# A change to a kernel

A Trainium2 kernel in Tile. Each change is traced through the code before it is run; then its result is given, and at the end why.

## The inputs

From the reference program:

~~~python
D_MODEL = 1024
BATCH = 1
SEQ = 1024
DEPTH = 1
GRID_W = 64
HEAD_DIM = 64
D_MIX = D_MODEL
A_HEADS = 8
A_KV_HEADS = 2
B_HEADS = 8
A_WIDTH = A_HEADS * HEAD_DIM
A_KV_WIDTH = A_KV_HEADS * HEAD_DIM
B_WIDTH = B_HEADS * HEAD_DIM
SPLITS = (A_WIDTH, A_KV_WIDTH, A_KV_WIDTH, A_WIDTH, B_WIDTH, B_WIDTH, B_WIDTH, B_WIDTH)
D_IN = sum(SPLITS)
Q_BLOCK = 128
AXIS_DIM = HEAD_DIM // 2
ROPE_PAIRS = AXIS_DIM // 2
ROPE_THETA = 10000.0
NA_KH = 8
NA_KW = 16
NA_COL_BLOCK = 16
NA_BAND = NA_COL_BLOCK + NA_KW
EPS = 1e-6
kernel_name = "hymba_gqa_axialrope_natten_encoder"
_drawn_inputs = setup_inputs
def setup_inputs(seed: int = 0) -> dict:
    key = jax.random.key(seed)
    ks = jax.random.split(key, 9)
    x = jax.random.normal(ks[0], (BATCH, SEQ, D_MODEL), jnp.float32)
    norm_gain = 1.0 + 0.02 * jax.random.normal(ks[1], (DEPTH, D_MODEL), jnp.float32)
    w_in = jax.random.normal(ks[2], (DEPTH, D_MODEL, D_IN), jnp.float32) * D_MODEL ** -0.5
    q_norm_a = 1.0 + 0.02 * jax.random.normal(ks[3], (DEPTH, HEAD_DIM), jnp.float32)
    k_norm_a = 1.0 + 0.02 * jax.random.normal(ks[4], (DEPTH, HEAD_DIM), jnp.float32)
    na_rpb = 0.02 * jax.random.normal(ks[5], (DEPTH, B_HEADS, 2 * NA_KH - 1, 2 * NA_KW - 1), jnp.float32)
    w_out = jax.random.normal(ks[6], (DEPTH, D_MIX, D_MODEL), jnp.float32) * D_MIX ** -0.5
    final_norm_gain = 1.0 + 0.02 * jax.random.normal(ks[7], (D_MODEL,), jnp.float32)
    return {"x": x, "norm_gain": norm_gain, "w_in": w_in, "q_norm_a": q_norm_a,
            "k_norm_a": k_norm_a, "na_rpb": na_rpb, "w_out": w_out,
            "final_norm_gain": final_norm_gain}
def setup_inputs(seed=0):
    import zlib
    import numpy as np
    out = dict(_drawn_inputs(seed))
    spreads = {}
    factors = {'norm_gain': 8.0,
     'q_norm_a': 8.0,
     'k_norm_a': 8.0,
     'na_rpb': 34.614,
     'final_norm_gain': 8.194}
    for name, (base, spread) in spreads.items():
        noise = np.random.default_rng([zlib.crc32(name.encode()), seed]).standard_normal(out[name].shape)
        drawn = base * np.exp(spread * noise) if base else spread * noise
        out[name] = __import__('jax').numpy.asarray(drawn.astype(out[name].dtype))
    for name, factor in factors.items():
        out[name] = (out[name] * factor).astype(out[name].dtype)
    return out
~~~

## The kernel

This version passes the check below. Parts that the changes do not touch are left out, as marked.

~~~python
from contextlib import ExitStack
import numpy as np
import concourse.bass as bass
import concourse.tile as tile
from concourse import mybir
from concourse._compat import with_exitstack
F32 = mybir.dt.float32
F16 = mybir.dt.float16
BF16 = mybir.dt.bfloat16
AF = mybir.ActivationFunctionType
OP = mybir.AluOpType
AX = mybir.AxisListType
PSUM = bass.MemoryType.PSUM
P = 128
KC = 8
NU = 8
GC = 256
# ... lines 18 to 34 stand in the diff
         "p32": (AREA + 14464, 1536, 2)}
BIAS = {(0, 0): ("ar", 18432), (0, 1): ("rq", 8320), (1, 0): 0, (1, 1): 1}
KVA, QA, QB, KB, VB, GA, GB = 0, 1, 3, 5, 7, 11, 9
ROW0 = [min(max(r - 4, 0), 8) for r in range(16)]
class Flow:
    def __init__(self):
        self.slot = 0
# ... lines 42 to 49 stand in the diff
    def add(self, *gens):
        self.queue += gens
    def fill(self, n):
        self.credit += n
        while self.credit >= 1.0 and self.queue:
            try:
                next(self.queue[0])
                self.credit -= 1.0
            except StopIteration:
                self.queue.pop(0)
# ... lines 60 to 71 stand in the diff
            last()
        self.run("end")
        self.slot += 1
@with_exitstack
def kernel_body(ctx: ExitStack, tc: tile.TileContext, x: bass.AP, w: bass.AP, wo: bass.AP,
                              gain_in: bass.AP, gain_out: bass.AP, qk_gain: bass.AP, rpb: bass.AP,
                              rope: bass.AP, colmask: bass.AP, headmask: bass.AP, out: bass.AP):
    nc = tc.nc
    act, dve, pool, pe, sp = nc.scalar, nc.vector, nc.gpsimd, nc.tensor, nc.sync
    one = ctx.enter_context(tc.tile_pool(name="one", bufs=1))
    wraw = ctx.enter_context(tc.tile_pool(name="wraw", bufs=2))
    whl = ctx.enter_context(tc.tile_pool(name="whl", bufs=2))
    tiny = ctx.enter_context(tc.tile_pool(name="tiny", bufs=8))
    ps_s = ctx.enter_context(tc.tile_pool(name="ps_s", bufs=2, space=PSUM))
    ps_v = ctx.enter_context(tc.tile_pool(name="ps_v", bufs=2, space=PSUM))
# ... lines 87 to 98 stand in the diff
        t = store[:, off // 4:off // 4 + int(np.prod(shape)) * n // 4]
        t = t if n == 4 else t.bitcast(dt)
        if len(shape) == 1:
            return t
        names = "abcdef"[:len(shape)]
        return t.rearrange(f"p ({' '.join(names)}) -> p {' '.join(names)}", **dict(zip(names, shape)))
    def area(off, shape, dt):
        return carve(ar, off + 16384, shape, dt)
    turn = {}
    def slot(kind, shape, dt):
        off, size, n = SLOTS[kind]
        k = turn[kind] = turn.get(kind, -1) + 1
        off += k % n * size
        return area(off, shape[1:], dt) if off < AREA else carve(rq, off - AREA, shape[1:], dt)
    def w4(i, shape, dt, name):
        return carve(ar, i * 4096, shape[1:], dt)
    def r6(i, shape, dt, name):
        if i >= 2:
            return carve(rq, (i - 2) * 6144, shape[1:], dt)
        return one.tile(shape, dt, tag=f"r{i}", name=name)
    def tn(name, n=1, tag="t"):
        return tiny.tile([P, n], F32, tag=tag, name=name)
    raw, wp, late, x2 = {}, {}, {}, {}
    def load_w(g):
        raw[g] = wraw.tile([P, KC, GC], F32, tag="raw", name=f"raw{g}")
# ... lines 124 to 129 stand in the diff
    gain = ps_s.tile([P, 1024], F32, tag="s", name="gain_p")
    dve.memset(ones, 1.0)
    mh = one.tile([P, NU], F32, name="mh")
    pool.memset(mh, -0.5)
    qkg = one.tile([P, 4, D], F32, name="qkg")
    def load_x(u):
        xts.append(w4(u % NX, [P, 1024], F32, f"x{u}"))
        (act if u == 0 else sp).dma_start(xts[u], rows_of(x, u, 1024, 0, 1024))
    sp.dma_start(grow, dap(gain_in, 0, [[1024, 1], [1, 1024]]))
    load_x(0)
    for c in range(2):
        cs = slice(c * 512, (c + 1) * 512)
        pe.matmul(gain[:, cs], ones, grow[:, cs], start=True, stop=True)
    raw[0] = wraw.tile([P, KC, GC], F32, tag="raw", name="raw0")
# ... lines 144 to 146 left out
    raw[1] = wraw.tile([P, KC, GC], F32, tag="raw", name="raw1")
# ... lines 148 to 152 left out
    S_, RC, EC = 0, 17, 34
    GX, GXI, GQ, GK, SCA = 51, 52, 53, 54, 55
    SCB, NSB, FB, VF = 56, 58, 60, 62
    G2 = 70
    NSA, SHA = 80, 81
    def col(i, n=1):
        return sm[:, i:i + n]
# ... lines 160 to 163 left out
    tabs = one.tile([P, 4, NU, D], F32, tag="klo", name="tabs")
# ... lines 165 to 168 left out
    def tables():
        for k, dst in ((0, GQ), (2, GK)):
            dve.tensor_reduce(out=col(dst), in_=qkg[:, k, :], axis=AX.X, op=OP.max, apply_absolute_value=True)
            dve.tensor_scalar(col(dst), col(dst), 1e-30, 2.0 ** -12, op0=OP.max, op1=OP.mult)
        dve.tensor_tensor(col(SCA), col(GQ), col(GK), op=OP.mult)
        dve.tensor_scalar(col(SCA), col(SCA), 0.125, None, op0=OP.mult)
        dve.tensor_scalar(col(NSA), col(SCA), -1.0, None, op0=OP.mult)
        dve.tensor_scalar(col(SHA), col(SCA), 1e-30, -1.0 / LN_P, op0=OP.max, op1=OP.mult)
        dve.reciprocal(col(SHA), col(SHA))
        for dst in (GQ, GK):
            dve.reciprocal(col(dst), col(dst))
        for k in range(4):
            dve.tensor_scalar(qkg[:, k, :], qkg[:, k, :], col(GQ if k < 2 else GK), None, op0=OP.mult)
    def scale_tab(k):
        pool.tensor_tensor(tabs[:, k], tabs[:, k % 2], qkg[:, k:k + 1, :].to_broadcast([P, NU, D]), op=OP.mult)
# ... lines 184 to 190 stand in the diff
            act.activation(junk, xts[u], AF.Square, accum_out=xr[u][:, :1])
        else:
            dve.tensor_tensor_reduce(out=junk, in0=xts[u], in1=xts[u], scale=1.0, scalar=0.0, op0=OP.mult,
                                     op1=OP.add, accum_out=xr[u][:, :1])
    def x_rs(u):
        t = xr[u]
        dve.tensor_scalar(t[:, :1], t[:, :1], 1.0 / 1024, EPS, op0=OP.mult, op1=OP.add)
        pool.tensor_tensor(t[:, 1:], t[:, :1], mh[:, :1], op=OP.pow)
        pool.tensor_tensor(t[:, 1:], t[:, 1:], col(GX), op=OP.mult)
    def x_y(u):
        dve.scalar_tensor_tensor(xts[u], xts[u], xr[u][:, 1:], gain, op0=OP.mult, op1=OP.mult)
        act.activation(xhl[u][:, 0], xts[u], AF.Copy)
        x_t(u, 0)
    def x_lo(u, e):
        e.tensor_tensor(xhl[u][:, 1], xts[u], xhl[u][:, 0], op=OP.subtract)
        x_t(u, 1)
    def x_t(u, i):
        sp.dma_start_transpose(hT[i][:, :, u * P:(u + 1) * P], xhl[u][:, i])
    ahead = []
# ... lines 210 to 216 stand in the diff
            if g == 15:
# ... lines 218 to 238 stand in the diff
            act.activation(wp[g][0][:, s], raw[g][:, s], AF.Copy, scale=col(S_ + g))
    def prep_d(g):
        ready.add(g)
        n = KC if g == 0 else KC // 2
        for i in range(0, KC, n):
            s = slice(i, i + n)
# ... lines 245 to 256 stand in the diff
            dve.tensor_scalar(col(RC + g), col(RC + g), col(GXI), None, op0=OP.mult)
        if g in (KVA, QA, QA + 1):
            t = col(EC + g)
            dve.reciprocal(t, col(RC + g))
            dve.tensor_tensor(t, t, t, op=OP.mult)
            dve.tensor_scalar(t, t, EPS, None, op0=OP.mult)
        if g >= GB and g < 13:
            dve.tensor_scalar(col(G2 + g - GB), col(RC + g), 0.5, None, op0=OP.mult)
        if g == KB + 1:
            fin_scales()
# ... lines 267 to 283 stand in the diff
            t = col(SCB + hh)
            dve.tensor_tensor(t, col(RC + QB + hh), col(RC + KB + hh), op=OP.mult)
            dve.tensor_scalar(t, t, 2.0 ** 28 / 8, None, op0=OP.mult)
            dve.tensor_scalar(col(NSB + hh), t, -1.0, None, op0=OP.mult)
        dve.reciprocal(col(FB, 2), col(SCB, 2))
    def vfac():
        for hh in range(2):
            t = tn(f"vf{hh}", 1, "ws")
            dve.tensor_tensor(t, col(RC + VB + hh), col(G2 + hh), op=OP.mult)
            dve.tensor_scalar(col(VF + 4 * hh, 4), t.to_broadcast([P, 4]), 2.0 ** 14, None, op0=OP.mult)
    def chunks(ops, n, then=None):
        for i in range(0, len(ops), n):
            for o in ops[i:i + n]:
                pe.matmul(*o[0], **o[1])
            if i + n >= len(ops):
                (then or sums_now)()
            elif 2 * i + 2 * n == len(ops) == 24 and n == 3:
# ... lines 301 to 308 stand in the diff
            seq = [(k, a, b) for a, b in ((0, hi), (1, hi), (0, lo)) for k in range(KC)]
        else:
            seq = [(k, a, b) for k in range(KC) for a, b in trips]
        for i in range(2):
            ops = [((pt[:, i], lhs(a, k, 2 * up + i), b[:, k]), dict(start=n == 0, stop=n == 23))
                   for n, (k, a, b) in enumerate(seq)]
            yield from chunks(ops, 6, (lambda: evac(pt)) if i else None)
    def from_h(a, k, u):
# ... lines 317 to 322 stand in the diff
    qTa = [carve(rq, 8192 * i, [NU, 4, P], F16) for i in range(2)]
    klo1 = carve(rq, 16384, [NU, P], F16)
    def norm_rope(g, up, src, nh, kq, done):
        n = 2 * nh
        s3 = src.rearrange("p a (h d) -> p a h d", d=D)
        if g == KVA:
            both = slot("both", [P, 2, 2, nh, D], F32)
        else:
            both = w4((0, 1, 8, 9)[up] if g == QA + 1 else 4 + up, [P, 2, 2, nh, D], F32, f"qn{g}_{up}")
        qn, t2 = both[:, 0], both[:, 1]
        sq = t2
        t = tiny.tile([P, 2, NU], F32, tag="t8", bufs=4, name=f"nt{g}_{up}")
        def a():
            act.activation(qn, s3, AF.Copy)
            act.activation(sq, s3, AF.Square)
# ... lines 338 to 356 left out
    def qa_gen(hh, up):
        def evac(pt):
# ... lines 359 to 363 left out
                at(2, "mid", lambda: dve.tensor_tensor(stg[:, :, :, b:b + D], q, stg[:, :, :, a:a + D], op=OP.subtract))
# ... lines 365 to 370 left out
    def kva_gen(up):
        def evac(pt):
# ... lines 373 to 381 left out
            def fin(k):
                def hi():
                    act.activation(stg[:, :, :2, :D], k, AF.Copy)
                    act.activation(stg[:, :, :2, D:], k, AF.Copy)
                at(2, "pre", hi)
                def lo():
                    for h, to in ((0, stg[:, :, 2]), (1, stg_l)):
                        dve.tensor_tensor(to.rearrange("p i (e d) -> p i e d", d=D),
                                          k[:, :, h, None, :].to_broadcast([P, 2, 2, D]),
                                          stg[:, :, h].rearrange("p i (e d) -> p i e d", d=D), op=OP.subtract)
# ... lines 392 to 399 left out
    qTb = [[one.tile([P, 4, 4, P], F16, tag=f"q{i}{R}", name=f"qTb{i}{R}") for R in range(2)] for i in range(2)]
    khh = one.tile([P, NH, 1024], F16, tag="khh", name="khh")
    def qb_gen(hh, up):
        def evac(pt):
            stg = slot("stg", [P, 2, 2, 2, 2, D], F16)
            p4 = pt.rearrange("p a (h e d) -> p a h e d", e=2, d=D)
            def hi():
                for e in range(2):
                    act.activation(stg[:, :, :, e, e, :], p4[:, :, :, e, :], AF.Copy, scale=2.0 ** -14)
            def lo():
                for e in range(2):
                    for i in range(2):
                        dve.scalar_tensor_tensor(stg[:, i, :, e, 1 - e, :], p4[:, i, :, e, :], 2.0 ** -14,
                                                 stg[:, i, :, e, e, :], op0=OP.mult, op1=OP.subtract)
# ... lines 414 to 421 stand in the diff
        if "klo" not in late:
            late["klo"] = one.tile([P, 4, 1024], F16, tag="klo", name="klo")
        klo = late["klo"]
        hi, lo = wp[KB + hh]
        pt = proj_tile(f"kb{hh}_{pr}_{R}").rearrange("p a b -> p (a b)")
        ops = []
        for k in range(KC):
            for a, b in ((0, hi), (1, hi), (0, lo)):
                ops.append(((pt, b[:, k, pr * P:(pr + 1) * P], hT[a][:, k, R * 512:(R + 1) * 512]),
                            dict(start=len(ops) == 0, stop=len(ops) == 23)))
        def evac():
            if R == 0:
                khs[0] = slot("stg", [P, 1024], F16)
# ... lines 435 to 443 stand in the diff
                        for half in range(2):
                            sp.dma_start(khh[half * D:(half + 1) * D, 2 * pp + e], kt[e * D:(e + 1) * D])
                at(1, "post", cp)
        yield from chunks(ops, 3, evac)
    vb = [carve(rq, 0, [NU, 4, 2 * D + 2], F16), area(VB1, [NU, 4, 2 * D + 2], F16)]
    def vb_gen(hh, up):
        def evac(pt):
# ... lines 451 to 478 stand in the diff
    def group(g, gens):
        def first(gen):
            prep(g + 1)
            yield from gen
        return [first(gens[0]) if g < 16 else gens[0], *gens[1:]]
    pv, sums, pts, hls = {}, {}, {}, {}
    def a_qk(i, hh, u, h):
        s = ps_s.tile([P, 1024], F32, tag="s", name=f"s{hh}_{u}_{h}")
# ... lines 487 to 491 left out
                      start=False, stop=True)
        nm = tn(f"nm{hh}_{u}_{h}")
        o = 4096 * (i % RING)
        hl, p32 = carve(ar, o, [2, 1024], F16), carve(ar, o + 2048, [1024], F32)
# ... lines 496 to 502 stand in the diff
        dve.tensor_tensor(hl[:, 1], p32, hl[:, 0], op=OP.subtract)
        if i % 4 == 3:
            pt = one.tile([P, 16, P], F16, tag="gain", name=f"pt{hh}_{u}_{h}")
        else:
            pt = carve(ar, 4096 * RING + 2048 + 4096 * (i % 4), [16, P], F16)
        sp.dma_start_transpose(pt, hl.rearrange("p a b -> p (a b)"))
        pts[hh, u, h] = pt
    def a_pv(i, hh, u, h):
        if h == 0:
            pv[hh, u] = ps_v.tile([P, 512], F32, tag="pv", name=f"pv{hh}_{u}")[:, :4 * (D + 1)].rearrange("p (h d) -> p h d", h=4)
        o = pv[hh, u][:, h]
        pt = pts.pop((hh, u, h))
        for kt in range(8):
            pe.matmul(o, pt[:, kt], va[:, kt, hh, v_hi], start=kt == 0, stop=False)
            pe.matmul(o[:, :D], pt[:, kt], va[:, kt, hh, v_lo], start=False, stop=False)
            pe.matmul(o, pt[:, 8 + kt], va[:, kt, hh, v_hi], start=False, stop=kt == 7)
        if h == 3:
            def evac():
                sm4 = tn(f"sum{hh}_{u}", 4, "sum")
                dve.reciprocal(sm4, pv[hh, u][:, :, D])
# ... lines 523 to 541 stand in the diff
    banks = []
    def bank(kind):
        if not banks:
            two = [ps_s.tile([P, 2, 512], F32, tag="s", name=f"sb{i}") for i in range(2)]
            banks.extend(t[:, i] for t in two for i in range(2))
            banks.extend(ps_v.tile([P, 512], F32, tag="pv", name=f"pvb{i}") for i in range(2))
        k = turn[kind] = turn.get(kind, -1) + 1
        return banks[k % 3 if kind == "sb" else 3 + k % 3]
    def b_qk(i, u, h):
        hh, h4i = divmod(h, 4)
        a, n = keys(u)
        w = n * P
        ks = slice(a * P, a * P + w)
        s = bank("sb")[:, :w]
        q = qTb[hh][u // 4][:, u % 4, h4i]
        r0 = (h % 2) * D
        pe.matmul(s, q, khh[:, h, ks], start=True, stop=False)
# ... lines 559 to 564 stand in the diff
                                 op0=OP.add, op1=OP.max, accum_out=mx)
        dve.tensor_scalar(mx, mx, col(NSB + hh), LN_P, op0=OP.mult, op1=OP.add)
        act.activation(p32, t, AF.Exp, bias=mx, scale=col(SCB + hh))
        act.activation(hl[:, 0], t, AF.Exp, bias=mx, scale=col(SCB + hh))
        hls["b", u, h] = (hl, p32)
    def b_lo(i, u, h):
        hl, t = hls.pop(("b", u, h))
        dve.tensor_tensor(hl[:, 1], t, hl[:, 0], op=OP.subtract)
        pt = slot("ptb", [P, 2 * keys(u)[1], P], F16)
        sp.dma_start_transpose(pt, hl.rearrange("p a b -> p (a b)"))
        pts["b", u, h] = pt
    def b_pv(i, u, h):
        hh = h // 4
# ... lines 578 to 581 left out
        pt = pts.pop(("b", u, h))
# ... lines 583 to 586 left out
        if h % 4 == 3:
            def evac():
                assert (u // 2, hh * GC) in ready
                s4 = tn(f"sumb{u}_{hh}", 4, "sumb")
                dve.reciprocal(s4, pv["b", u, hh][:, :, D])
                dve.tensor_tensor(s4, s4, col(VF + 4 * hh, 4), op=OP.mult)
                ot = slot("ob", [P, 4, D], F32)
                dve.tensor_tensor(ot, pv["b", u, hh][:, :, :D], s4[:, :, None].to_broadcast([P, 4, D]), op=OP.mult)
# ... lines 595 to 622 stand in the diff
            sp.dma_start_transpose(mT[u][k], osp[u][k])
    def alloc_x2():
        c = one.tile([P, 4, 1024], F32, tag="hT1", name="x2b")
        for u in range(4):
            x2[u] = c[:, u]
        load_x2(0)
        load_x2(1)
    def more_x2():
        for u in (2, 3):
            pool.tensor_copy(x2[u][:, :1], x2[1][:, :1])
            load_x2(u)
    def load_x2(u):
        pool.dma_start(x2[u], rows_of(x, u, 1024, 0, 1024))
    def out_gen(jobs, done=()):
        pt = proj_tile(f"po{jobs[0][0]}_{jobs[0][1]}")
        rw = tn(f"rw{jobs[0][0]}_{jobs[0][1]}", 2, "rw")
        def add():
            for i, (u, g) in enumerate(jobs):
# ... lines 641 to 656 stand in the diff
                               for n, (l, r) in enumerate(seq)], 6, then if i == len(jobs) - 1 else None)
    fts = {}
    def fin_a(u, h):
        if h == 0:
# ... lines 661 to 666 stand in the diff
        dve.tensor_scalar(t[:, 2:3], t[:, 2:3], 1.0 / 1024, EPS, op0=OP.mult, op1=OP.add)
# ... lines 668 to 674 stand in the diff
    with tc.manual_schedule(engines={act.engine, dve.engine, pool.engine, sp.engine}):
        x_sq(0, act)
        scale_gain()
        prep_a(0)
# ... lines 679 to 684 left out
        prep_c(0)
# ... lines 686 to 730 left out
    prep_e(1)
# ... lines 732 to 735 left out
    load_w(2)
    gate[3] = 5
    x_lo(7, dve)
    load_w(3)
    for p in range(11):
        fl.step(PAIR)
    fl.add(*group(3, [qb_gen(0, up) for up in UP]))
    fl.add(*group(4, [qb_gen(1, up) for up in UP]))
# ... lines 744 to 776 stand in the diff
    fl.add(*group(10, [g_gen(10, up, mixB, slice(GC, 512), True) for up in UP]))
# ... lines 778 to 791 stand in the diff
        return out_gen([(u, 13), (u, 14)], [(u, 0)]), *last
    def hooks2(i):
# ... lines 794 to 811 stand in the diff
    for _ in range(3):
        fl.step(0)
def _columns():
    perm = np.array([a * 32 + h * 16 + i for h in range(2) for a in range(2) for i in range(16)])
# ... lines 816 to 856 left out
def kernel(**inputs):
# ... lines 858 to 864 left out
    for name in _INS:
        a = np.ascontiguousarray(laid[name])
        arrays[f"in_{name}_dram"] = a
        args.append(nc.dram_tensor(f"in_{name}_dram", a.shape, _mybir.dt.from_np(a.dtype), kind="ExternalInput").ap())
    for i, (shape, dtype) in enumerate(_OUTS):
        dt = _mybir.dt.from_np(np.dtype(dtype))
        args.append(nc.dram_tensor(f"out_{i}_dram", shape, dt, kind="ExternalOutput").ap())
# ... lines 872 to 876 left out
~~~

## The check

Each version is built for the chip and then run in the instruction-level simulator with its race detector on. The run must end, and the outputs must be finite and agree with the reference within bounds. A version can fail by a data race, a semaphore race, a deadlock, NaN or inf, wrong values, a read of memory that it has not written, or a refusal by the build. The simulator fills memory that was never written with NaN and refuses most reads of bytes that still belong to an earlier tile. Tile gives a tile its slot at its first write; tiles of one tag take their slots in the order in which the code first writes them, while other ready work may be reordered; a deadlock over slots is found when the kernel is built.

## Change 1, to the kernel above

~~~diff
--- before.py
+++ after.py
@@ -18,17 +18,19 @@
 NH = 8
 D = 64
 NX = 4
+BASE_A, BASE_B = (1.8, 2.4, 2.7), (0.8, 1.5, 1.55)
+HAND = 6
 SKEW_A, SKEW_B = 4, 5
 FILL_A = [(4, 4.2), (7, 3.4)]
 FILL_A_END = 3
-FILL_B = [(12, 3.4), (24, 3), (2, 2.5)]
-FILL_B_END = 3
-SPLIT_AT = (26, 27, 29, 31, 39, 55, 56)
-PREP = {2: 4, 3: 0, 4: 2, 12: 0, 13: 0}
+FILL_B = [(13, 3.25), (12, 2.95), (22, 3.45)]
+FILL_B_END = 3.2
+SPLIT_AT = (22, 24, 27, 31, 39, 47, 55)
+PREP = {2: 4, 3: 0, 4: 2}
 NEG = -1.0e38
 EPS = 1e-6
 LN_P = 14.0 * float(np.log(2.0))
-AREA = 34816
+AREA, MIX = 34816, 51328
 RING, VB1 = 5, 24576
 SLOTS = {"both": (16384, 2048, 4), "qc": (24576, 2048, 2), "stg1": (28672, 2048, 3), "stg": (18432, 2048, 3),
          "t": (0, 1536, 5), "ptb": (7680, 1536, 5), "ob": (15360, 1024, 1), "th": (16384, 16512, 2), "y": (16384, 2048, 1),
@@ -42,8 +44,38 @@
         self.due = {}
         self.queue = []
         self.credit = 0.0
+        self.jobs = []
+        self.base = None
+        self.budget = {}
+        self.left = {}
     def at(self, delay, pos, fn, *a):
         self.due.setdefault((self.slot + delay, pos), []).append((fn, a))
+    def job(self, eng, cost, fn, *a, delay=1, late=1, key=None):
+        self.jobs.append((late, self.slot + delay, self.number(), eng, cost, fn, a, key))
+    def need(self, key, done):
+        while not done():
+            j = min((j for j in self.jobs if j[7] == key), key=lambda j: j[2])
+            self.jobs.remove(j)
+            self.left[j[3]] = self.left.get(j[3], 0.0) - j[4]
+            j[5](*j[6])
+    def number(self):
+        self.count = getattr(self, "count", 0) + 1
+        return self.count
+    def urgent(self):
+        for j in sorted((j for j in self.jobs if j[0] == 0), key=lambda j: j[2]):
+            self.jobs.remove(j)
+            j[5](*j[6])
+    def work(self, eng):
+        b = self.budget.get(eng)
+        self.left[eng] = 1e9 if b is None else min(self.left.get(eng, 0.0), 0.5 * b) + b
+        while True:
+            due = sorted(j for j in self.jobs if j[3] == eng and j[1] <= self.slot and (j[0] == 0 or j[4] / 2 < self.left[eng]))
+            if not due:
+                return
+            j = due[0]
+            self.jobs.remove(j)
+            self.left[eng] -= j[4]
+            j[5](*j[6])
     def run(self, pos):
         for fn, a in self.due.pop((self.slot, pos), []):
             fn(*a)
@@ -60,12 +92,17 @@
         if not self.queue:
             self.credit = 0.0
     def step(self, n, first=None, second=None, last=None):
+        if self.base:
+            us = self.base[0] + 0.654 * n
+            self.budget = {"act": us - self.base[1], "dve": us - self.base[2]}
         self.run("pre")
+        self.work("act")
         if first:
             first()
-        self.run("mid")
         if second:
             second()
+        self.run("mid")
+        self.work("dve")
         self.run("post")
         self.fill(n)
         if last:
@@ -87,12 +124,12 @@
     ps_p = ctx.enter_context(tc.tile_pool(name="ps_p", bufs=2, space=PSUM))
     ctx.enter_context(tc.manual_schedule(engines={pe.engine}))
     fl = Flow()
-    at = fl.at
+    at, job = fl.at, fl.job
     def dap(t, off, ap):
         return bass.AP(tensor=t.tensor, offset=t.offset + off, ap=ap)
     def rows_of(t, u, width, off, n):
         return dap(t, 8 * u * width + off, [[64 * width, 16], [width, 8], [1, n]])
-    ar = one.tile([P, 12832], F32, name="ar")
+    ar = one.tile([P, 16928], F32, name="ar")
     rq = one.tile([P, 9, 512], F32, name="rq").rearrange("p a b -> p (a b)")
     def carve(store, off, shape, dt):
         n = 4 if dt == F32 else 2
@@ -124,6 +161,8 @@
         if g in gate:
             pool.tensor_copy(raw[g][:, 0, :1], xr[gate[g]][:, 1:])
         pool.dma_start(raw[g], w[g] if g < 13 else wo[g - 13])
+        if g > 4:
+            squares(g, 4 if g < 13 else 3)
     xts, gate = [], {}
     ones = area(0, [P], F32)[:1]
     grow = one.tile([P, 1024], F32, tag="gain", name="gain_i")[:1]
@@ -184,7 +223,7 @@
     hT = [one.tile([P, KC, 1024], F16, tag=f"hT{i}", name=f"hT{i}") for i in range(2)]
     xhl, xr = {}, {}
     def x_sq(u, e):
-        xhl[u] = one.tile([P, 2, 1024], F16, tag=f"m{u % 4}", name=f"xhl{u}")
+        xhl[u] = carve(ar, MIX + 4096 * (u % 4), [2, 1024], F16)
         xr[u] = tn(f"xs{u}", 2, "xs")
         junk = xhl[u][:, 0].bitcast(BF16)
         if e is act:
@@ -210,7 +249,7 @@
     def proj_tile(name):
         return ahead.pop(0) if ahead else ps_p.tile([P, 2, GC], F32, tag="pj", name=name)
     wss = {}
-    def prep_a(g):
+    def alloc_wp(g):
         if g < 15:
             t = whl.tile([P, 2, KC, GC], F16, tag="whl", name=f"whl{g}")
         else:
@@ -218,21 +257,38 @@
                 late["w"] = one.tile([P, 2, 2, KC, GC], F16, tag="hT0", name="whl15")
             t = late["w"][:, g - 15]
         wp[g] = (t[:, 0], t[:, 1])
-        wss[g] = tn(f"wss{g}", 1, "ws")
+    def prep_a(g):
+        alloc_wp(g)
+        wss[g] = [tn(f"wss{g}", 1, "ws")]
         if g:
-            act.activation(wp[g][0].bitcast(BF16), raw[g], AF.Square, accum_out=wss[g])
+            act.activation(wp[g][0].bitcast(BF16), raw[g], AF.Square, accum_out=wss[g][0])
             return
         late["half"] = tn("wssh", 1, "ws")
         act.activation(wp[g][0][:, :4].bitcast(BF16), raw[g][:, :4], AF.Square, accum_out=late["half"])
+    QUARTERS = [slice(i, i + 2) for i in range(0, KC, 2)]
+    def squares(g, delay):
+        wss[g] = [tn(f"wss{g}_{k}", 1, "ws") for k in range(4)]
+        def quarter(i):
+            o = (carve(ar, 16384 + SLOTS["th"][0] + (turn.get("th", 0) + 1) % 2 * SLOTS["th"][1], [512], BF16)
+                 if "b" in late else va_more)
+            act.activation(o.rearrange("p (k c) -> p k c", c=GC), raw[g][:, QUARTERS[i]], AF.Square, accum_out=wss[g][i])
+            if i == 3:
+                job("act", 0, pend.append, g, late=0.1, key=("sq", g))
+        for i in range(4):
+            job("act", 0.75, quarter, i, delay=delay, late=3 if g < 13 else 1.2, key=("sq", g))
     def prep_a2(g):
         dve.tensor_tensor_reduce(out=wp[g][0][:, 4:].bitcast(BF16), in0=raw[g][:, 4:], in1=raw[g][:, 4:], scale=1.0,
-                                 scalar=late["half"], op0=OP.mult, op1=OP.add, accum_out=wss[g])
+                                 scalar=late["half"], op0=OP.mult, op1=OP.add, accum_out=wss[g][0])
     def prep_b(g):
         pt = ahead.append(proj_tile(f"wt{g}")) or ahead[-1]
-        top = [a.bitcast(BF16)[:, 1:2] for a in (mh[:, :1], wss[g])]
-        pe.matmul(pt[:, 0, :1], top[0].to_broadcast([P, P]), top[1], start=True, stop=True)
-        dve.tensor_scalar(wss[g], pt[:, 0, :1], -2.0 ** -27, 1e-30, op0=OP.mult, op1=OP.add)
-        pool.tensor_tensor(col(S_ + g), wss[g], mh[:, :1], op=OP.pow)
+        top = [a.bitcast(BF16)[:, 1:2] for a in (mh[:, :1], *wss[g])]
+        n = len(wss[g])
+        for i in range(n):
+            pe.matmul(pt[:, 0, :1], top[0].to_broadcast([P, P]), top[1 + i], start=i == 0, stop=i == n - 1)
+        t = wss[g][0]
+        dve.tensor_scalar(t, pt[:, 0, :1], -2.0 ** -27, 1e-30, op0=OP.mult, op1=OP.add)
+        pool.tensor_tensor(col(S_ + g), t, mh[:, :1], op=OP.pow)
+        scaled.add(g)
     def prep_c(g):
         for i in range(0, KC, KC // 2):
             s = slice(i, i + KC // 2)
@@ -245,12 +301,29 @@
             dve.scalar_tensor_tensor(wp[g][1][:, s], raw[g][:, s], col(S_ + g), wp[g][0][:, s], op0=OP.mult, op1=OP.subtract)
         if g > 1:
             prep_e(g)
-        if g > 14:
-            t = wraw.tile([P, 2, 1024], F32, tag="raw", name=f"x2{g}")
-            for i in range(2):
-                x2[2 * g - 26 + i] = t[:, i]
-                load_x2(2 * g - 26 + i)
-    ready = set()
+    def split(g):
+        alloc_wp(g)
+        def hi(i):
+            q = QUARTERS[i]
+            act.activation(wp[g][0][:, q], raw[g][:, q], AF.Copy, scale=col(S_ + g))
+            job("dve", 0.72, lo, i, delay=0, late=0.5 if g > 11 else 2, key=g)
+        def lo(i):
+            q = QUARTERS[i]
+            dve.scalar_tensor_tensor(wp[g][1][:, q], raw[g][:, q], col(S_ + g), wp[g][0][:, q], op0=OP.mult, op1=OP.subtract)
+            if i < 3:
+                return
+            ready.add(g)
+            prep_e(g)
+            if g + 2 < 17:
+                at(1, "pre", load_w, g + 2)
+            if g > 14:
+                t = wraw.tile([P, 2, 1024], F32, tag="raw", name=f"x2{g}")
+                for i in range(2):
+                    x2[2 * g - 26 + i] = t[:, i]
+                    load_x2(2 * g - 26 + i)
+        for i in range(4):
+            job("act", 0.3 if g == 14 else 0.6, hi, i, late=0.5 if g > 11 else 2, key=g)
+    ready, scaled = set(), set()
     def prep_e(g):
         dve.reciprocal(col(RC + g), col(S_ + g))
         if g < 13:
@@ -267,17 +340,32 @@
         if g == GB + 1:
             vfac()
     pend = []
+    want = set()
+    def need_w(g):
+        if g not in scaled:
+            fl.need(("sq", g), lambda: g in pend or g in scaled)
+            fl.urgent()
+            sums_now()
+        fl.need(g, lambda: g in ready)
+    def try_split(g):
+        if g in want and g in scaled:
+            split(g)
     def prep(g):
-        d = PREP.get(g, 1)
-        at(d + 1, "pre", prep_a, g)
-        at(d + 2, "mid", pend.append, g)
+        if g < 5:
+            d = PREP.get(g, 1)
+            at(d + 1, "pre", prep_a, g)
+            at(d + 2, "mid", pend.append, g)
+        else:
+            want.add(g)
+            try_split(g)
     def sums_now():
-        while pend:
+        while pend and not any(j[0] == 0 for j in fl.jobs):
             g = pend.pop(0)
             prep_b(g)
-            at(1, "pre", prep_c, g)
-            at(1, "post", prep_d, g)
-            if g + 2 < 17:
+            try_split(g)
+            if g < 5:
+                at(1, "pre", prep_c, g)
+                at(1, "post", prep_d, g)
                 at(2, "pre", load_w, g + 2)
     def fin_scales():
         for hh in range(2):
@@ -301,8 +389,8 @@
                 sums_now()
             yield
     def proj_pair(g, up, lhs, evac):
+        need_w(g)
         pt = proj_tile(f"pj{g}_{up}")
-        assert g in ready
         hi, lo = wp[g]
         trips = ((0, hi), (0, lo), (1, hi))
         if (g, up) in ((KVA, 0), (QA, 0)):
@@ -317,6 +405,7 @@
         return hT[a][:, k, u * P:(u + 1) * P]
     kTa = r6(0, [P, NU, 3, P], F16, "kTa")
     va_all = r6(1, [P, 3072], F16, "va")
+    va_more = va_all[:, 2080:2592].bitcast(BF16)
     va = va_all[:, :NU * 2 * (2 * D + 2)].rearrange("p (u h d) -> p u h d", u=NU, h=2)
     v_hi, v_lo = slice(0, D + 1), slice(D + 2, 2 * D + 2)
     pool.memset(va[:, :, :, D:D + 1], 1.0)
@@ -414,8 +503,8 @@
                 j = 2 * up % 4
                 sp.dma_start_transpose(qTb[hh][up // 2][:, j:j + 2].rearrange("p j h t -> p (j h) t"),
                                        stg.rearrange("p i a b c d -> p (i a b c d)"))
-            at(1, "pre", hi)
-            at(1, "mid", lo)
+            job("act", 0.8, hi, late=0)
+            job("dve", 1.2, lo, late=0)
         yield from proj_pair(QB + hh, up, from_h, evac)
     khs = {}
     def kb_gen(hh, pr, R):
@@ -435,9 +524,9 @@
             kt = khs[0]
             cs = slice(R * 512, (R + 1) * 512)
             pp = 2 * hh + pr
-            at(1, "pre", lambda: act.activation(kt[:, cs], pt, AF.Copy, scale=2.0 ** -14))
-            at(1, "mid", lambda: dve.scalar_tensor_tensor(klo[:, pp, cs], pt, 2.0 ** -14, kt[:, cs],
-                                                          op0=OP.mult, op1=OP.subtract))
+            job("act", 0.6, lambda: act.activation(kt[:, cs], pt, AF.Copy, scale=2.0 ** -14), late=0)
+            job("dve", 0.7, lambda: dve.scalar_tensor_tensor(klo[:, pp, cs], pt, 2.0 ** -14, kt[:, cs],
+                                                          op0=OP.mult, op1=OP.subtract), late=0)
             if R == 1:
                 def cp():
                     for e in range(2):
@@ -451,28 +540,29 @@
             v = vb[hh][:, 2 * up:2 * up + 2]
             pool.memset(v[:, :, :, D:D + 1], 1.0)
             p4 = pt.rearrange("p a (h d) -> p a h d", d=D)
-            at(1, "pre", lambda: act.activation(v[:, :, :, :D], p4, AF.Copy, scale=2.0 ** -14))
+            job("act", 0.6, lambda: act.activation(v[:, :, :, :D], p4, AF.Copy, scale=2.0 ** -14), late=0)
             def lo():
                 for i in range(2):
                     dve.scalar_tensor_tensor(v[:, i, :, v_lo], p4[:, i], 2.0 ** -14, v[:, i, :, :D],
                                              op0=OP.mult, op1=OP.subtract)
-            at(1, "mid", lo)
+            job("dve", 0.9, lo, late=0)
         yield from proj_pair(VB + hh, up, from_h, evac)
     mixA, mixB = {}, {}
     def g_gen(g, up, mix, cols, isb):
         def evac(pt):
             th = slot("th", [P, 2, GC], F32)
-            at(1, "pre", lambda: act.activation(th, pt, AF.Tanh, scale=col(G2 + g - GB)))
+            job("act", 0.7, lambda: act.activation(th, pt, AF.Tanh, scale=col(G2 + g - GB)), late=0)
             m = mix[up][:, :, cols]
             def mul():
                 if isb:
                     dve.scalar_tensor_tensor(m, th, 1.0, pt, op0=OP.add, op1=OP.mult)
                     ready.add((up, cols.start))
                     return
-                dve.scalar_tensor_tensor(th, th, 1.0, pt, op0=OP.add, op1=OP.mult)
-                dve.scalar_tensor_tensor(m, th, col(G2 + g - GB), m, op0=OP.mult, op1=OP.mult)
+                pool.tensor_scalar(th, th, 1.0, col(G2 + g - GB), op0=OP.add, op1=OP.mult)
+                dve.tensor_tensor(m, m, pt, op=OP.mult)
+                pool.tensor_tensor(m, m, th, op=OP.mult)
                 ready.add(("a", up, cols.start))
-            at(1, "mid", mul)
+            job("dve", 0.75, mul, late=0)
             if g == GA + 1 and up == 3:
                 at(1, "post", alloc_x2)
         yield from proj_pair(g, up, from_h, evac)
@@ -496,7 +586,7 @@
         dve.tensor_tensor_reduce(out=hl[:, 1].bitcast(BF16), in0=s, in1=col(SHA).to_broadcast([P, 1024]), scale=col(NSA),
                                  scalar=3e38, op0=OP.add, op1=OP.min, accum_out=nm)
         act.activation(p32, s, AF.Exp, bias=nm, scale=col(SCA))
-        at(0, "post", lambda: act.activation(hl[:, 0], p32, AF.Copy))
+        at(0, "mid", lambda: act.activation(hl[:, 0], p32, AF.Copy))
         hls[hh, u, h] = (hl, p32)
     def a_lo(i, hh, u, h):
         hl, p32 = hls.pop((hh, u, h))
@@ -523,19 +613,20 @@
                 dve.tensor_scalar(sm4, sm4, col(RC + KVA), 2.0 ** 14, op0=OP.mult, op1=OP.mult)
                 m = mixA[u // 2][:, u % 2, hh * GC:(hh + 1) * GC].rearrange("p (h d) -> p h d", d=D)
                 dve.tensor_tensor(m, pv[hh, u][:, :, :D], sm4[:, :, None].to_broadcast([P, 4, D]), op=OP.mult)
-            at(1, "mid", evac)
+            job("dve", 0.85, evac, late=0)
     bias = {}
     masks = (colmask, headmask)
-    def load_bias(ty, hh):
+    def load_bias(ty, hh, m, load_m):
         to = BIAS[ty, hh]
-        if not bias:
-            turn["th"] = 0
         b = bias[ty, hh] = (r6(to, [P, 4, 384], F32, f"bias{hh}") if isinstance(to, int) else
                             (area(to[1], [4, 384], F32) if to[0] == "ar" else carve(rq, to[1], [4, 384], F32)))
-        m = slot("th", [P, 384], F32)
         sp.dma_start(b, rpb[hh])
-        sp.dma_start(m, masks[ty])
-        dve.scalar_tensor_tensor(b, b, col(FB + hh), m[:, None, :].to_broadcast([P, 4, 384]), op0=OP.mult, op1=OP.add)
+        if load_m:
+            sp.dma_start(m, masks[ty])
+        def make(h):
+            dve.scalar_tensor_tensor(b[:, h], b[:, h], col(FB + hh), m, op0=OP.mult, op1=OP.add)
+            ready.add(("bias", ty, hh, h))
+        return make
     def keys(u):
         a = max(u - 1, 0)
         return a, min(u + 1, NU - 1) - a + 1
@@ -559,6 +650,7 @@
         pe.matmul(s, q[r0:r0 + D], late["klo"][r0:r0 + D, h // 2, ks], start=False, stop=True)
         t, p32 = slot("t", [P, w], F32), slot("p32", [P, w], F32)
         hl = t.bitcast(F16).rearrange("p (a b) -> p a b", a=2)
+        assert ("bias", int(0 < u < NU - 1), hh, h4i) in ready
         b = bias[int(0 < u < NU - 1), hh][:, h4i, (a - u + 1) * P:(a - u + 1 + n) * P]
         mx = tn(f"mx{u}_{h}")
         dve.tensor_tensor_reduce(out=t, in0=s, in1=b, scale=1.0, scalar=-3e38,
@@ -595,28 +687,40 @@
                 m = mixB[u // 2][:, u % 2, hh * GC:(hh + 1) * GC].rearrange("p (h d) -> p h d", d=D)
                 pool.tensor_tensor(m, m, ot, op=OP.mult)
                 ready.add(("b", u, hh))
-            at(1, "mid", evac)
+            job("dve", 0.85, evac, late=0)
     mT, rws, osp = {}, {}, {}
     def mixed(u):
         return mixA[u // 2][:, u % 2], mixB[u // 2][:, u % 2]
-    def os_a(u):
-        assert all({("b", u, c), ("a", u // 2, c * GC)} <= ready for c in range(2))
+    OSD = 1
+    LO = (1, 1, 1, 1, 1.1, 1.5, 1.5, 1.5)
+    def os_start(u):
+        if not all({("b", u, c), ("a", u // 2, c * GC)} <= ready for c in range(2)):
+            at(1, "post", os_start, u)
+            return
         t = rws[u] = tn(f"os{u}", 4, "os")
         hl = one.tile([P, 2, 1024], F16, tag=f"q{u % 2}0", name=f"mhl{u}")
         osp[u] = [hl[:, 0], hl[:, 1]]
-        for i, m in enumerate(mixed(u)):
-            act.activation(osp[u][0][:, i * 512:(i + 1) * 512].bitcast(BF16), m, AF.Square, accum_out=t[:, i:i + 1])
-        dve.tensor_tensor(t[:, 0:1], t[:, 0:1], t[:, 1:2], op=OP.add)
-        dve.tensor_scalar(t[:, 0:1], t[:, 0:1], 2.0 ** -30, 1e-36, op0=OP.mult, op1=OP.add)
-        pool.tensor_tensor(t[:, 2:3], t[:, 0:1], mh[:, :1], op=OP.pow)
-    def os_b(u):
-        t, (hi, lo) = rws[u], osp[u]
-        for i, m in enumerate(mixed(u)):
-            act.activation(hi[:, i * 512:(i + 1) * 512], m, AF.Copy, scale=t[:, 2:3])
-        dve.reciprocal(t[:, 3:4], t[:, 2:3])
-        for i, m in enumerate(mixed(u)):
-            c = slice(i * 512, (i + 1) * 512)
-            dve.scalar_tensor_tensor(lo[:, c], m, t[:, 2:3], hi[:, c], op0=OP.mult, op1=OP.subtract)
+        ms = mixed(u)
+        cs = [slice(i * 512, (i + 1) * 512) for i in range(2)]
+        def sq():
+            act.activation(osp[u][0][:, cs[1]].bitcast(BF16), ms[1], AF.Square, accum_out=t[:, 0:1])
+            job("dve", 0.95, scale, delay=0, late=LO[u], key=("os", u))
+        def scale():
+            dve.tensor_tensor_reduce(out=osp[u][0][:, cs[0]].bitcast(BF16), in0=ms[0], in1=ms[0], scale=1.0, scalar=t[:, 0:1],
+                                     op0=OP.mult, op1=OP.add, accum_out=t[:, 1:2])
+            dve.tensor_scalar(t[:, 1:2], t[:, 1:2], 2.0 ** -30, 1e-36, op0=OP.mult, op1=OP.add)
+            pool.tensor_tensor(t[:, 2:3], t[:, 1:2], mh[:, :1], op=OP.pow)
+            for i in range(2):
+                job("act", 0.72, hi, i, delay=OSD, late=LO[u], key=("os", u))
+        def hi(i):
+            act.activation(osp[u][0][:, cs[i]], ms[i], AF.Copy, scale=t[:, 2:3])
+            job("dve", 0.8, lo, i, delay=0, late=LO[u], key=("os", u))
+        def lo(i):
+            dve.scalar_tensor_tensor(osp[u][1][:, cs[i]], ms[i], t[:, 2:3], osp[u][0][:, cs[i]], op0=OP.mult, op1=OP.subtract)
+            if i:
+                dve.reciprocal(t[:, 3:4], t[:, 2:3])
+                os_c(u)
+        job("act", 0.82, sq, delay=2, late=LO[u], key=("os", u))
     def os_c(u):
         mT[u] = [m.bitcast(F16).rearrange("p (a b) -> p a b", b=P) for m in mixed(u)]
         for k in range(2):
@@ -641,16 +745,15 @@
                 cs = slice((g - 13) * GC, (g - 12) * GC)
                 dve.scalar_tensor_tensor(x2[u][:, cs], pt[:, i], rw[:, i:i + 1], x2[u][:, cs], op0=OP.mult, op1=OP.add)
         def then():
-            at(1, "mid", add)
+            job("dve", 0.5 * len(jobs), add, late=0)
             if jobs[-1] == (1, 13):
                 at(1, "post", more_x2)
             for u, h in done:
-                at(1, "post", fin_a, u, h)
-                if h:
-                    at(1, "post", fin_b, u)
+                job("act", 0.82, fin_a, u, h, delay=2, late=2)
         for i, (u, g) in enumerate(jobs):
+            need_w(g)
+            fl.need(("os", u), lambda: u in mT)
             dve.tensor_tensor(rw[:, i:i + 1], rws[u][:, 3:4], col(RC + g), op=OP.mult)
-            assert g in ready
             hi, lo = wp[g]
             seq = [(mT[u][a][:, k], b[:, k]) for k in range(KC) for a, b in ((0, hi), (0, lo), (1, hi))]
             yield from chunks([((pt[:, i], l, r), dict(start=n == 0, stop=n == 23))
@@ -661,6 +764,8 @@
             fts[u] = (tn(f"of{u}", 4, "of"), slot("y", [P, 2, 512], BF16))
         t, y = fts[u]
         act.activation(y[:, h], x2[u][:, h * 512:(h + 1) * 512], AF.Square, accum_out=t[:, h:h + 1])
+        if h:
+            job("dve", 2.0, fin_b, u, delay=0, late=2)
     def fin_b(u):
         t = fts[u][0]
         dve.tensor_tensor(t[:, 2:3], t[:, 0:1], t[:, 1:2], op=OP.add)
@@ -668,7 +773,7 @@
         pool.tensor_tensor(t[:, 3:], t[:, 2:3], mh[:, :1], op=OP.pow)
         for h in range(2):
             cs = slice(h * 512, (h + 1) * 512)
-            dve.scalar_tensor_tensor(x2[u][:, cs], x2[u][:, cs], t[:, 3:], gout[:, cs], op0=OP.mult, op1=OP.mult)
+            dve.scalar_tensor_tensor(x2[u][:, cs], x2[u][:, cs], t[:, 3:], late["gout"][:, cs], op0=OP.mult, op1=OP.mult)
             (act if u == 7 and h else sp).dma_start(rows_of(out, u, 1024, h * 512, 512), x2[u][:, cs])
     UP = range(4)
     PAIR = 8.0
@@ -744,33 +849,39 @@
     fl.add(*group(5, [kb_gen(0, pr, R) for pr in range(2) for R in range(2)]))
     fl.add(*group(6, [kb_gen(1, pr, R) for pr in range(2) for R in range(2)]))
     def bias_gen():
-        at(8, "pre", load_bias, 0, 0)
+        def go():
+            make = load_bias(0, 0, area(SLOTS["th"][0] + SLOTS["th"][1], [384], F32), True)
+            for h in range(4):
+                job("dve", 0.5, make, h, delay=5, late=2)
+        at(8, "pre", go)
         return
         yield
     fl.add(bias_gen())
     fl.add(*group(7, [vb_gen(0, up) for up in UP]))
     fl.add(*group(8, [vb_gen(1, up) for up in UP]))
     for up in UP:
-        mixA[up] = one.tile([P, 2, 512], F32, tag=f"m{up}", name=f"mA{up}")
-    def run_units(units, skew, qk, lo, pvf, n, hooks=None, drain=True):
-        m = len(units)
-        for i in range(m + (skew if drain else 0)):
+        mixA[up] = carve(ar, MIX + 4096 * up, [2, 512], F32)
+    def run_units(units, skew, qk, lo, pvf, n, hooks=None, by_hand=0):
+        m, hand = len(units), ExitStack()
+        for i in range(m + skew):
+            if i == by_hand:
+                hand.enter_context(tc.manual_schedule(engines={e.engine for e in (act, dve, pool, sp)}))
             first = (lambda: qk(i, *units[i])) if i < m else None
             second = (lambda: lo(i - 1, *units[i - 1])) if 1 <= i <= m else None
             last = (lambda: pvf(i - skew, *units[i - skew])) if i >= skew else None
             if hooks:
                 hooks(i)
             fl.step(n(i), first, second, last)
+        return hand
     ua = [(hh, u, h) for hh in range(2) for u in range(NU) for h in range(4)]
     def rates(head, rest):
         per = [r for n, r in head for _ in range(n)]
         return lambda i: per[i] if i < len(per) else rest
     n_head = sum(n for n, _ in FILL_A)
     mid = (6 * 32 - sum(n * r for n, r in FILL_A) - FILL_A_END * SKEW_A) / (64 - n_head) + 0.02
-    run_units(ua, SKEW_A, a_qk, a_lo, a_pv, rates(FILL_A + [(64 - n_head, mid)], FILL_A_END))
-    fl.fill(1000)
-    gout = one.tile([P, 1024], F32, tag="gain", name="gain_o")
-    sp.dma_start(gout, dap(gain_out, 0, [[0, P], [1, 1024]]))
+    fl.base = BASE_A
+    with run_units(ua, SKEW_A, a_qk, a_lo, a_pv, rates(FILL_A + [(64 - n_head, mid)], FILL_A_END), by_hand=HAND):
+        fl.fill(1000)
     for up in UP:
         mixB[up] = w4(up, [P, 2, 512], F32, f"mB{up}")
     fl.add(*group(9, [g_gen(9, up, mixB, slice(0, GC), True) for up in UP]))
@@ -778,14 +889,23 @@
     ga = [[g_gen(GA + i, up, mixA, slice(i * GC, i * GC + GC), False) for up in UP] for i in range(2)]
     fl.add(*group(11, ga[0][:2]), *ga[1][:2], *ga[0][2:], *group(12, ga[1][2:]))
     ub = [(u, h) for u in range(NU) for h in range(NH)]
+    late["b"] = True
+    ms = one.tile([P, 1024], F32, tag="gain", name="masks")
     def hooks(i):
         for k, (ty, hh) in enumerate(((0, 1), (1, 0), (1, 1))):
             if i == k:
-                load_bias(ty, hh)
-    for g in range(13, 17):
-        fl.add(*group(g, [out_gen([(2 * up, g), (2 * up + 1, g)],
-                                  [(2 * up + i, (g - 14) // 2) for i in range(2)] if g % 2 == 0 else ())
-                          for up in range(2)]))
+                make = load_bias(ty, hh, ms[:, ty * 384:ty * 384 + 384], k < 2)
+                for h in range(4):
+                    job("dve", 0.5, make, h, delay=2 + 2 * k, late=1)
+        if i == 16:
+            late["gout"] = one.tile([P, 1024], F32, tag="gain", name="gain_o")
+            sp.dma_start(late["gout"], dap(gain_out, 0, [[0, P], [1, 1024]]))
+    def outs(g, up):
+        return out_gen([(2 * up, g), (2 * up + 1, g)], [(2 * up + i, (g - 14) // 2) for i in range(2)] if g % 2 == 0 else ())
+    def row(u, g):
+        return out_gen([(u, g), (u, g + 1)], [(u, (g - 13) // 2)])
+    fl.add(*group(13, [outs(13, 0)]), *group(14, [outs(14, 0)]), row(2, 13), row(3, 13))
+    fl.add(*group(15, [outs(15, 0)]), outs(16, 0), row(2, 15), row(3, 15))
     def out_row(u):
         last = ([out_gen([(u, 15), (u, 16)], [(u, 1)])] if u < NU - 1 else
                 [out_gen([(u, 15)]), out_gen([(u, 16)], [(u, 1)])])
@@ -794,18 +914,20 @@
         hooks(i)
         for u, k in enumerate(SPLIT_AT):
             if i - SKEW_B == k:
-                at(1, "post", os_a, u)
-                at(2, "pre", os_b, u)
-                at(3, "pre", os_c, u)
-    fl.add(*out_row(4))
-    run_units(ub, SKEW_B, b_qk, b_lo, b_pv, rates(FILL_B, FILL_B_END), hooks2)
+                at(1, "post", os_start, u)
+    for u in (4, 5, 6):
+        fl.add(*out_row(u))
+    fl.base = BASE_B
+    with run_units(ub, SKEW_B, b_qk, b_lo, b_pv, rates(FILL_B, FILL_B_END), hooks2):
+        pass
+    fl.base, fl.budget = None, {}
     fl.step(0)
-    os_a(7)
-    os_b(7)
+    os_start(7)
     while fl.queue:
-        fl.step(PAIR)
-    os_c(7)
-    for u in range(5, NU):
+        fl.step(PAIR / 2)
+    while 7 not in mT:
+        fl.step(0)
+    for u in range(7, NU):
         fl.add(*out_row(u))
         while fl.queue:
             fl.step(PAIR)
~~~

### Trace

1. The diff in order.
- Constants: new bases, rates, `SPLIT_AT`, and `MIX = 51328`.
- `Flow` gains `job`, `need`, `urgent` and `work`. `step` moves "mid" after `second`.
- `ar` grows from 12832 to 16928 words. `xhl` and `mixA` leave tags m0..m3 for `ar`.
- Weight squares become four quarter jobs with four "ws" tiles. `prep_b` accumulates four matmuls. `split` replaces `prep_c`/`prep_d` for g >= 5. `va_more` is scratch.
- Evacuations become late=0 jobs. The A gate multiplies partly on Pool.
- Bias is built per head, with masks in a "gain" tile. `gout` is loaded at i == 16.
- `os_*` and `fin_*` become job chains. Output order changes. Manual scheduling covers four more engines.

2. Space and carving. `ar` is 16928*4 = 67712 bytes, and MIX + 4*4096 = 67712, so the last carve ends at the edge. Growth is 16384 bytes and the four lost tags held 4*4096, so the total is unchanged. "th" slot 1 starts at 16384+16384+16512 = 49280 and ends at 51328, exactly `MIX`. `va` uses 8*2*130 = 2080 of 3072 halves. `va_more` is 2080..2592, which is 512 BF16, matching two slices of 256.

3. Does the `xhl`/`mixA` overlap lose an ordering that the tags gave? Both are now regions of the one tile `ar`, so a later write depends on earlier overlapping reads through the access history. `mixA` is first written by the evacuation of `a_pv`, after the x phase has issued its transposes. Ordered.

4. Are "ws" tiles enough (bufs=8)? `squares(g)` takes four. `load_w(g + 2)` is scheduled only from the end of `split(g)`, which follows `prep_b(g)`. At most g+1 and g+2 are live: eight. `vfac` takes its two in `prep_e(10)`, before `load_w(12)`, when only squares(11) can be live. It fits.

5. `prep_b`: four matmuls into `pt[:, 0, :1]`, start at i == 0 and stop at i == 3, with [P,1] BF16 moving operands. That is one accumulation group, and the Trainium skill's PSUM page makes the first matmul clear the written bits. The result only sets a scale, which `col(RC + g)` inverts, so truncation to the upper half does not bias outputs.

6. ps_p has two slots. In `out_gen`, `pt` is taken and then `need_w` may take a "wt" tile. Could the previous tile still hold a slot? `fl.urgent()` issues its pending evacuation before `sums_now()`, and elsewhere `sums_now` refuses while a late=0 job exists. So wt and pt share two slots; wt is popped by the next projection. No cycle.

7. `split(5)`: `hi` 0..3 on Act, each queuing `lo` on DVE. Sorting by (late, slot, number) keeps lo 0..3 in order, and numbers are unique, so functions are never compared. Only i == 3 marks ready and frees `raw`. whl g replaces whl g-2: `want` is set when group g-1 starts. For 13 that is `group(12, ga[1][2:])`, after all gens of 11. For 15, the tag is hT0, wanted at the start of `outs(14,0)`, after every projection from `hT`.

8. Squares scratch in the B phase: the slot after the last "th". Evacuations come every 8 credits, at about 3 per step, so one per fill. When tanh k is issued, slot k-1 has had its multiply issued in an earlier step, and Act waits on Pool through `ar`. Before any "th" use the scratch is slot 1, which holds the (0,0) mask. Its `make` jobs are due 13 slots after `bias_gen`, while the two VB groups behind it need 64 credits at about 2.9, or 22 slots. DVE budget there is about 1.0 per slot against roughly 0.8 of work, so they are issued in A.

9. Bias in B. (0,1) is due at slot 2 and needed at i = 4; DVE left there is about 2.06 against four jobs of 0.5. (1,0) is due at 5 and needed at 8; (1,1) due at 8, needed at 12. The asserts in `b_qk` cover each head. By i = 15 every (1,1) head is asserted, so at i = 16 the masks have no reader left when `gain_o` takes the tag. The first masks write at i = 0 follows the last A probability tile, read at i = 67 of A. r1 goes to bias(1,1) at i = 2; `late["b"]` already sends squares away from `va_more`.

10. `fl.need(("os", u), ...)` takes `min` of the keyed jobs, so an absent job would stop the build. Groups 9..12 hold 128 credits. FILL_B gives 42.25 + 35.4 = 77.65 by i = 25, then 50.35/3.45 = 14.6, so `outs(13, 0)` starts near i = 39. os_start(0) and (1) are posted at i = 27 and 29 and, with gate A for up=0 complete at 88 credits, run about i = 29-30. Row 2 starts near 44 (posted 32), row 3 near 46 (36), out_row(4) near 59 (44), 5 near 64 (52), 6 near 69 (60). All have jobs by then.

11. Could `mhl1` take tag q10 while `qTb[1][0]` is still read? Its last reader is u=3, h=7 at i = 31. os_start(1) runs at i = 30 and sq is delayed two slots, to 32. A `need` could pull it earlier, but none comes before 39. mhl0 takes q00, last read at i = 27, with sq at 30 or later. For mhl2, sq falls near 35; the os0 chain is several slots ahead and ranks earlier.

12. Gate A: `pool.tensor_scalar(th, ...)` and `pool.tensor_tensor(m, m, th)` touch SBUF only; in `mul`, DVE alone reads `pt`. GpSimd cannot touch PSUM, as the skill's PSUM page states, and it does not here. The product (th+1)*G2*m*pt is the same value in another order.

13. Tail: `budget = {}` gives every engine 1e9, so all due jobs run. os_start(7) follows `fl.step(0)`, which issues the last evacuation. The loop on `mT` ends after a few steps. After the last output, add falls at +1, and fin_a and fin_b at +2, within three steps. `fin_a(u,0)` precedes (u,1) by number.

14. Manual order on Act, DVE, Pool and SP: every slot wait found above (raw, whl, ws, gain, q, r0/r1) is on accesses issued earlier, so in-order queues do not close a cycle.

15. No fault was found. The riskiest access is the early reuse of q10 and "gain", closed by `delay=2` in `os_start` and by the bias asserts. The remaining risk is job timing under the budgets, which was only estimated. The forecast is a pass.

Verdict before the run: it passes the check (chance of passing: 77 in 100).

### Result

The version passed the check. It also gave the right result on a Trainium2 chip.

## Why change 1 passed

A near version was refused by the build:

~~~text
ValueError: I-5636: Engine Pool is invalid for TensorScalarPtr instruction. Must be DVE. A scalar_tensor_tensor runs only on the Vector engine (DVE), and the compiler refuses the program. Use nc.vector.scalar_tensor_tensor
  line 872, in run_units: fl.step(n(i), first, second, last)
  line 100, in step: self.work("dve")
  line 73, in work: j[5](*j[6])
  line 559, in mul: pool.scalar_tensor_tensor(m, th, col(G2 + g - GB), m, op0=OP.mult, op1=OP.mult)
~~~

From that version to this one (the hunks that bear on the fault; 18 others are left out):

~~~diff
--- before.py
+++ after.py
@@ -556,6 +559,7 @@
                     ready.add((up, cols.start))
                     return
-                dve.scalar_tensor_tensor(th, th, 1.0, pt, op0=OP.add, op1=OP.mult)
-                pool.scalar_tensor_tensor(m, th, col(G2 + g - GB), m, op0=OP.mult, op1=OP.mult)
+                pool.tensor_scalar(th, th, 1.0, col(G2 + g - GB), op0=OP.add, op1=OP.mult)
+                dve.tensor_tensor(m, m, pt, op=OP.mult)
+                pool.tensor_tensor(m, m, th, op=OP.mult)
                 ready.add(("a", up, cols.start))
             job("dve", 0.75, mul, late=0)
~~~

The gate on the A half could most easily have broken, in `mul`, where two of its products move to Pool. The message states the rule: a `scalar_tensor_tensor` runs only on the Vector engine, and Pool is invalid for it.

The near version's traceback ends in `mul`, on `pool.scalar_tensor_tensor(m, th, col(G2 + g - GB), m, op0=OP.mult, op1=OP.mult)`. Here that line is gone. `pool.tensor_scalar(th, th, 1.0, col(G2 + g - GB), op0=OP.add, op1=OP.mult)` has one tensor input, and `pool.tensor_tensor(m, m, th, op=OP.mult)` has two and no scalar. The build accepted both.

`pt` lies in PSUM, which the Trainium skill's PSUM page closes to GpSimd, so its product stays in `dve.tensor_tensor(m, m, pt, op=OP.mult)`. The result is still (th + 1) * G2 * m * pt, in another order.

The two versions also differ in 18 hunks that are not printed here. The near version's refusal came first, so it shows nothing about what those hunks change.

The trace in hindsight. The forecast was right. Step 12 met the deciding lines but asked only about PSUM and the product, not whether Pool accepts each instruction; the build's acceptance settles that.

False, step 8: "at about 2.9, or 22 slots". `mid` is (192 - 40.6 - 12) / 53 + 0.02 = 2.65, so 64 credits take about 24 slots. "DVE budget there is about 1.0 per slot" is also false: 1.8 + 0.654 * 2.65 - 2.7 is about 0.83. Against the step's own 0.8 of work the margin is thin. The assert on `("bias", int(0 < u < NU - 1), hh, h4i)` checks that each head was made before use, and the build passed it. It does not check that the mask in "th" slot 1 was still whole when the head was made; for that there are only the outputs, which agreed with the reference.

False in part, step 4: "scheduled only from the end of `split(g)`". For g = 3 and 4, `sums_now` schedules `load_w(g + 2)`, and so `squares(5)` and `squares(6)`. That still follows `prep_b(g)`, so the count of eight stands.

Step 3 rests on left-out x-phase lines; step 14 generalises without testing the start at `HAND`.

To carry over. When elementwise work moves from DVE to Pool, check each instruction form against what Pool accepts as well as its operands' memory: a `scalar_tensor_tensor` must stay on DVE, and no read of PSUM may go to Pool.
